# A change to a kernel

A Trainium2 kernel in Tile for eight cores. Each change is traced through the code before it is run; then its result is given, and at the end why.

## The inputs

From the reference program:

~~~python
D_MODEL = 1024
BATCH = 1
SEQ = 512
DEPTH = 2
N_MIXERS = 2
N_CONV = (DEPTH + 1) // 2
N_ATTN = DEPTH // 2
CONV_WIDTH = 31
N_HEADS = 8
HEAD_DIM = D_MODEL // (2 * N_HEADS)
V_DIM = 2 * HEAD_DIM
Q_BLOCK = 128
NUM_BUCKETS = 32
MAX_EXACT = NUM_BUCKETS // 2
MAX_DISTANCE = 128
D_FF = int(math.ceil(8 * D_MODEL / 3 / 256) * 256)
PLE_DIM = 256
EPS = 1e-6
kernel_name = "hybrid_conformer_diffattn_trunk"
_drawn_inputs = setup_float32
def setup_float32(seed: int = 0) -> dict:
    key = jax.random.key(0)
    ks = iter(jax.random.split(key, 64))
    f32 = jnp.float32
    def nrm(shape, scale):
        return jax.random.normal(next(ks), shape, f32) * scale
    def gain(shape):
        return 1.0 + nrm(shape, 0.05)
    D = D_MODEL
    return {
        "x": nrm((BATCH, SEQ, D), 1.0),
        "p": nrm((DEPTH, BATCH, SEQ, PLE_DIM), 1.0),
        "conv_norm_g": gain((N_CONV, D)),
        "conv_w_pw1": nrm((N_CONV, D, 2 * D), D ** -0.5),
        "conv_b_pw1": nrm((N_CONV, 2 * D), 0.02),
        "conv_dw_w": nrm((N_CONV, CONV_WIDTH, D), CONV_WIDTH ** -0.5),
        "conv_dw_b": nrm((N_CONV, D), 0.02),
        "conv_ln_g": gain((N_CONV, D)),
        "conv_ln_b": nrm((N_CONV, D), 0.02),
        "conv_w_pw2": nrm((N_CONV, D, D), D ** -0.5),
        "conv_b_pw2": nrm((N_CONV, D), 0.02),
        "attn_norm_g": gain((N_ATTN, D)),
        "attn_w_qkv": nrm((N_ATTN, D, 3 * D), D ** -0.5),
        "attn_q_norm_g": gain((N_ATTN, HEAD_DIM)),
        "attn_k_norm_g": gain((N_ATTN, HEAD_DIM)),
        "attn_lambda_q1": nrm((N_ATTN, HEAD_DIM), 0.1),
        "attn_lambda_k1": nrm((N_ATTN, HEAD_DIM), 0.1),
        "attn_lambda_q2": nrm((N_ATTN, HEAD_DIM), 0.1),
        "attn_lambda_k2": nrm((N_ATTN, HEAD_DIM), 0.1),
        "attn_sub_norm_g": gain((N_ATTN, V_DIM)),
        "attn_w_o": nrm((N_ATTN, D, D), D ** -0.5),
        "rel_bias": nrm((NUM_BUCKETS, N_HEADS), 0.5),
        "ffn_norm_g": gain((DEPTH, D)),
        "ffn_w_gate": nrm((DEPTH, D, D_FF), D ** -0.5),
        "ffn_w_up": nrm((DEPTH, D, D_FF), D ** -0.5),
        "ffn_w_down": nrm((DEPTH, D_FF, D), D_FF ** -0.5),
        "ple_norm_g": gain((DEPTH, D)),
        "ple_w_gate": nrm((DEPTH, D, D), D ** -0.5),
        "ple_w_proj": nrm((DEPTH, PLE_DIM, D), PLE_DIM ** -0.5),
    }
def setup_float32(seed=0):
    import zlib
    import numpy as np
    out = dict(_drawn_inputs(seed))
    spreads = {}
    factors = {'conv_b_pw1': 3.077,
     'conv_ln_b': 3.371,
     'attn_q_norm_g': 3.123,
     'attn_k_norm_g': 3.233,
     'attn_lambda_k1': 2.939,
     'attn_lambda_k2': 4.573,
     'attn_sub_norm_g': 2.749,
     'ple_norm_g': 5.69}
    for name, (base, spread) in spreads.items():
        noise = np.random.default_rng([zlib.crc32(name.encode()), seed]).standard_normal(out[name].shape)
        drawn = base * np.exp(spread * noise) if base else spread * noise
        out[name] = __import__('jax').numpy.asarray(drawn.astype(out[name].dtype))
    for name, factor in factors.items():
        out[name] = (out[name] * factor).astype(out[name].dtype)
    return out
def setup_inputs():
    return {k: jnp.asarray(v).astype(jnp.bfloat16) for k, v in setup_float32(0).items()}
~~~

## The kernel

This version passes the check below.

~~~python
import contextlib
import math
import numpy as np
import concourse.bass as bass
from concourse import mybir
from concourse.masks import make_identity
AF = mybir.ActivationFunctionType
ALU = mybir.AluOpType
AX = mybir.AxisListType
BF = mybir.dt.bfloat16
F32 = mybir.dt.float32
H = mybir.dt.float16
I32 = mybir.dt.int32
MAGIC = 1597463007.0
RC = (1.876339316563275, -1.251581544281001, 0.37524306284942643)
G = [list(range(8))]
A8 = ("core_a", "core_b", "hbm")
EPS = 1e-6
LINIT = 0.8 - 0.6 * math.exp(-0.3 * 1)
NEG = -1.0e30
def input_shard_spec():
    return {
        "p": (None, None, A8, None),
        "conv_dw_w": (None, None, A8),
        "conv_dw_b": (None, A8),
        "rel_bias": (None, A8),
        "ffn_w_gate": (None, None, A8),
        "ffn_w_up": (None, None, A8),
        "ffn_w_down": (None, A8, None),
    }
def _onehot():
    n = np.arange(0, 512)
    nf = np.maximum(n, 1).astype(np.float32)
    large = 16 + (np.log(nf / np.float32(16)) / np.float32(math.log(8.0)) * np.float32(16)).astype(np.int32)
    large = np.minimum(large, 31)
    bucket = np.where(n < 16, n, large)
    oh = np.zeros((33, 640), np.float32)
    for i in range(640):
        d = 511 - i
        oh[bucket[d] if d >= 0 else 32, i] = 1.0
    import ml_dtypes
    return oh.astype(ml_dtypes.bfloat16)
def _bc(ap, n):
    return bass.AP(tensor=ap.tensor, offset=ap.offset, ap=[list(a) for a in ap.ap] + [[0, n]])
def _bcmid(ap, n):
    a = [list(x) for x in ap.ap]
    return bass.AP(tensor=ap.tensor, offset=ap.offset, ap=[a[0], [0, n]] + a[1:])
def kernel(tc, ins, outs):
    nc = tc.nc
    E = mybir.EngineType
    V, S, P, T = nc.vector, nc.scalar, nc.gpsimd, nc.tensor
    out = outs[0]
    with contextlib.ExitStack() as es:
        wp = es.enter_context(tc.sbuf_pool(name="w", bufs=1))
        ap_ = es.enter_context(tc.sbuf_pool(name="act", bufs=1))
        tp = es.enter_context(tc.sbuf_pool(name="tmp", bufs=2))
        pp = es.enter_context(tc.psum_pool(name="ps", bufs=8))
        dp = es.enter_context(tc.tile_pool(name="dr", bufs=1, space=bass.MemoryType.DRAM))
        def bank(shape=(128, 512), dt=F32):
            return pp.tile(list(shape), dt, name="bank", tag="bank")
        def dep_on(inst, dep, cls=mybir.DependencyClass.Sync):
            if dep is not None:
                tc.add_manual_dep(
                    inst.ins, dep.ins.name, mybir.DependencyInfo(cls, mybir.DependencyReason.DATA), reason="order"
                )
        def load(dst, src, dep=None):
            i = nc.sync.dma_start(out=dst, in_=src if isinstance(src, bass.AP) else src[:])
            dep_on(i, dep)
            return i
        SETS = {"exp": "natural_log_exp_and_others", "silu": "silu_and_others"}
        NOSYNC = mybir.DependencyClass.NoSync
        act_state = {"pre": S.preload_act_table_set(SETS["silu"]), "users": []}
        def act_set(name):
            pre = S.preload_act_table_set(SETS[name])
            for u in act_state["users"]:
                dep_on(pre, u, NOSYNC)
            act_state.update(pre=pre, users=[])
        def act(dst, src, func, **kw):
            i = S.activation(dst, src, func, **kw)
            if func in (AF.Ln, AF.Exp, AF.Silu, AF.Tanh):
                dep_on(i, act_state["pre"], NOSYNC)
                act_state["users"].append(i)
            return i
        pid = nc.sync.partition_id()
        early = wp.tile([128, 8, 1024], BF, name="early", tag="wpg")
        xt = [early[:, i, :] for i in range(4)]
        rA = wp.tile([128, 128], BF, name="rowsA")
        rB = wp.tile([128, 128], BF, name="rowsB")
        rC = wp.tile([8, 128], BF, name="rowsC")
        V.memset(rA[:], 0.0)
        rows = {"dw": 0, "db": 31, "lg": 32, "lb": 40, "b2": 48}
        def v8(a):
            return a.rearrange("(k c) -> k c", c=128)
        def xload(i):
            load(xt[i], ins["x"][0][i * 128 : (i + 1) * 128, :])
        xload(0)
        load(rC[:], v8(ins["conv_norm_g"][0]))
        xload(1), xload(2), xload(3)
        pw1 = wp.tile([128, 8, 2, 128], BF, name="pw1", tag="wpp")
        w1v = ins["conv_w_pw1"][0].rearrange("(k p) (t c) -> p k t c", p=128, t=2)
        brep = wp.tile([1, 2, 128], BF, name="brep")
        for t in range(2):
            load(pw1[:, :, t, :], w1v[:, :, t, bass.ds(pid * 128, 128)])
        for t in range(2):
            load(brep[:, t, :], ins["conv_b_pw1"][0:1, t * 1024 : (t + 1) * 1024][:, bass.ds(pid * 128, 128)])
        load(rA[0:31, :], ins["conv_dw_w"][0])
        load(rA[31:32, :], ins["conv_dw_b"])
        load(rA[32:40, :], v8(ins["conv_ln_g"][0]))
        load(rA[40:48, :], v8(ins["conv_ln_b"][0]))
        load(rA[48:56, :], v8(ins["conv_b_pw2"][0]))
        xs = wp.tile([64, 1024], BF, name="xs")
        load(xs[:], ins["x"][0][bass.ds(pid * 64, 64), :])
        ident = wp.tile([128, 128], BF, name="ident")
        make_identity(nc, ident[:])
        identh = wp.tile([128, 128], H, name="identh")
        anti = wp.tile([128, 128], BF, name="anti")
        P.memset(anti[:], 0.0)
        P.affine_select(
            out=anti[:], in_=anti[:], compare_op=ALU.not_equal, fill=1.0, base=-127, pattern=[[1, 128]], channel_multiplier=1
        )
        id32 = wp.tile([128, 32], H, name="id32")
        def late_consts():
            for q in range(4):
                act(id32[q * 32 : q * 32 + 32, :], ident[q * 32 : q * 32 + 32, q * 32 : q * 32 + 32], AF.Copy)
            act(identh[:], ident[:], AF.Copy)
        warm = wp.tile([128, 512], BF, name="warm")
        V.memset(warm[:], 0.0)
        def spin(n, w=512):
            b = bank()
            for _ in range(n):
                T.matmul(b[:, 0:w], warm[:, 0:128], warm[:, 0:w], start=True, stop=True)
        bones = wp.tile([128, 128], BF, name="bones")
        P.memset(bones[:], 0.0)
        P.memset(bones[0:64, 0:64], 1.0)
        P.memset(bones[64:128, 64:128], 1.0)
        epst = wp.tile([128, 1], F32, name="epst")
        P.memset(epst[:], EPS)
        onesb = wp.tile([1, 128], BF, name="onesb")
        V.memset(onesb[:], 1.0)
        ones = wp.tile([128, 128], BF, name="ones")
        V.memset(ones[:], 1.0)
        onesh = wp.tile([128, 128], H, name="onesh")
        V.memset(onesh[:], 1.0)
        def rsqrt(dst, src, n, scale, bias=None):
            l = tp.tile([128, n], F32, name=f"ln{n}")
            act(l[:], src, AF.Ln, scale=scale, bias=epst[:] if bias is None else bias)
            return act(dst, l[:], AF.Exp, scale=-0.5)
        def vrsqrt(dst, v, n):
            y = tp.tile([128, n], F32, name=f"rsy{n}")
            V.tensor_scalar(y[:].bitcast(I32), v.bitcast(I32), -0.5, MAGIC, ALU.mult, ALU.add)
            t = tp.tile([128, n], F32, name=f"rst{n}")
            c = tp.tile([128, n], F32, name=f"rsc{n}")
            V.tensor_tensor(t[:], y[:], v, ALU.mult)
            V.tensor_tensor(t[:], t[:], y[:], ALU.mult)
            V.scalar_tensor_tensor(c[:], t[:], RC[1] / RC[2], t[:], ALU.add, ALU.mult)
            V.tensor_scalar(c[:], c[:], RC[2], RC[0], ALU.mult, ALU.add)
            V.tensor_tensor(dst, y[:], c[:], ALU.mult)
        vec = wp.tile([128, 128], F32, name="vecA")
        vech = wp.tile([128, 128], H, name="vecAh")
        vcg = wp.tile([128, 8], F32, name="vcg")
        def cv(nm, n=8):
            return vec[:, rows[nm] : rows[nm] + n]
        def cvh(nm, n=8):
            return vech[:, rows[nm] : rows[nm] + n]
        upad = ap_.tile([128, 544], H, name="upad")
        V.memset(upad[:, 0:30], 0.0)
        brepf = ap_.tile([128, 2, 128], BF, name="brepf")
        wdg = ap_.tile([128, 31, 32], H, name="wdg")
        xTs = [ap_.tile([128, 8, 128], H, name=f"xT{i}", tag=["rcv0", "rcv2", "rcv4", "ev0True"][i]) for i in range(4)]
        sx = ap_.tile([128, 4], F32, name="sx")
        rx = ap_.tile([128, 4], F32, name="rx")
        def xstat(i):
            j = tp.tile([128, 1024], BF, name="sqx", tag="vq")
            act(j[:], xt[i], AF.Square, accum_out=sx[:, i : i + 1])
        def xprep(i):
            b = bank((128, 8, 128), BF)
            for k in range(8):
                T.transpose(b[:, k, :], xt[i][:, k * 128 : (k + 1) * 128], ident[:])
            for f in range(2):
                sl = slice(4 * f, 4 * f + 4)
                V.tensor_tensor(xTs[i][:, sl, :], b[:, sl, :], _bc(vcg[:, sl], 128), ALU.mult)
        def glu_mm(hv):
            ps = bank((128, 2, 256))
            for q in range(2):
                for k in range(8):
                    T.matmul(
                        ps[:, q, :],
                        xTs[2 * hv + q][:, k, :],
                        pw1[:, k, :, :].rearrange("p t c -> p (t c)"),
                        start=(k == 0),
                        stop=(k == 7),
                    )
            return ps
        def glu(hv, ps):
            ag = tp.tile([128, 2, 2, 128], F32, name="ag", tag="rq")
            for q in range(2):
                V.scalar_tensor_tensor(
                    ag[:, q, :, :].rearrange("p t c -> p (t c)"),
                    ps[:, q, :],
                    rx[:, 2 * hv + q : 2 * hv + q + 1],
                    brepf[:].rearrange("p t c -> p (t c)"),
                    ALU.mult,
                    ALU.add,
                )
            t = tp.tile([128, 2, 128], H, name="sgx")
            act(t[:], ag[:, :, 1, :], AF.Tanh, scale=0.5)
            u = tp.tile([128, 2, 128], H, name="u")
            V.scalar_tensor_tensor(u[:], t[:], 1.0, ag[:, :, 0, :], ALU.add, ALU.mult)
            return u
        def glu_tr(hv, u):
            b = bank((128, 256), H)
            for q in range(2):
                T.transpose(b[:, q * 128 : (q + 1) * 128], u[:, q, :], identh[:])
            V.tensor_copy(upad[:, 30 + 256 * hv : 286 + 256 * hv], b[:])
        def conv(hv):
            sl = slice(256 * hv, 256 * hv + 256)
            for t in range(8):
                for i in range(4):
                    for j in range(4):
                        tap = j * 8 + t
                        if tap > 30:
                            continue
                        T.matmul(
                            pcs[i][j * 32 : j * 32 + 32, sl],
                            wdg[i * 32 : i * 32 + 32, tap, :],
                            upad[i * 32 : i * 32 + 32, tap + 256 * hv : tap + 256 * hv + 256],
                            start=(t == 0),
                            stop=(t == (6 if j == 3 else 7)),
                            skip_group_check=True,
                        )
        def conv_out(hv):
            sl = slice(256 * hv, 256 * hv + 256)
            for i in range(4):
                if i % 2:
                    V.tensor_copy(parts[i][:, sl], pcs[i][:, sl])
                else:
                    act(parts[i][:, sl], pcs[i][:, sl], AF.Copy)
        def conv_sum(hv):
            sl = slice(256 * hv, 256 * hv + 256)
            for i in range(4):
                T.matmul(pc[i * 32 : i * 32 + 32, sl], id32[:], parts[i][:, sl], start=True, stop=True, skip_group_check=True)
            h = 256 * hv
            V.tensor_scalar(cs[:, h : h + 128], pc[:, h : h + 128], 0.5, cv("db", 1), ALU.mult, ALU.add)
            act(cs[:, h + 128 : h + 256], pc[:, h + 128 : h + 256], AF.Identity, scale=0.5, bias=cv("db", 1))
        cs = ap_.tile([128, 512], H, name="cs")
        h0 = ap_.tile([128, 8, 64], F32, name="h0")
        parts = [ap_.tile([128, 512], H, name=f"part{i}", tag=["snd0", "snd2", "snd4", "hid"][i]) for i in range(4)]
        front = tc.manual_schedule(engines={E.Activation, E.DVE, E.PE})
        front.__enter__()
        spin(6)
        b = bank((128, 8), BF)
        T.transpose(b[:], rC[:], ident[0:8, 0:8])
        V.tensor_copy(vcg[:], b[:])
        for i in range(4):
            xstat(i)
            xprep(i)
            spin(2)
        vx = ap_.tile([128, 4], F32, name="vx")
        V.tensor_scalar(vx[:], sx[:], 1.0 / 1024, EPS, ALU.mult, ALU.add)
        vrsqrt(rx[:], vx[:], 4)
        late_consts()
        spin(6)
        pa = glu_mm(0)
        b = bank((128, 256))
        T.matmul(b[:], onesb[:], brep[:].rearrange("p t c -> p (t c)"), start=True, stop=True)
        act(brepf[:].rearrange("p t c -> p (t c)"), b[:], AF.Copy)
        b = bank((128, 128), BF)
        T.transpose(b[:], rA[:], ident[:])
        act(vech[:], b[:], AF.Copy)
        act(vec[:], b[:], AF.Copy)
        P.tensor_tensor(wdg[:], _bcmid(id32[:], 31), _bc(cvh("dw", 31), 32), ALU.mult)
        pg = glu_mm(1)
        ua = glu(0, pa)
        spin(2)
        glu_tr(0, ua)
        ub = glu(1, pg)
        pcs = [bank() for _ in range(4)]
        conv(0)
        glu_tr(1, ub)
        conv_out(0)
        conv(1)
        pc = bank()
        conv_sum(0)
        conv_out(1)
        conv_sum(1)
        pt = bank((128, 8, 64), BF)
        for k in range(8):
            T.transpose(pt[:, k, :], xs[:, k * 128 : (k + 1) * 128], ident[0:64, 0:64])
        V.tensor_tensor(h0[:], pt[:], _bc(cv("b2"), 64), ALU.add)
        front.__exit__(None, None, None)
        def wload(name, src, k, n, dep, chunk=2):
            tag = {"wo": "pw2", "pw2": "pw2"}.get(name, name.rstrip("01"))
            t = wp.tile([128, k, n], BF, name=name, tag=tag)
            sv = src[0 : k * 128, :].rearrange("(k p) n -> p k n", p=128)
            for a in range(0, k, chunk):
                load(t[:, a : a + chunk, :], sv[:, a : a + chunk, :], dep)
            return t
        pw2 = wload("pw2", ins["conv_w_pw2"][0], 8, 1024, None)
        cr = ap_.tile([128, 8, 64], H, name="cr")
        def a2a(dst, src):
            with tc.collective(replica_groups=G, shared_outs=[dst], sems=1) as cc:
                inc = cc.remote_dma_broadcast_einops(dst, src, remote_sem=cc.sems[0], rearrange="R p S f -> S p R f")
                cc.wait_inc(cc.sems[0], inc, acquire=[dst])
        a2a(cr[:], cs[:].rearrange("p (s f) -> p s f", s=8))
        def sum_bcast(ps, src, w=None):
            for k in range(8):
                i = T.matmul(ps, (w or ones)[:], src[:, k, :], start=(k == 0), stop=(k == 7))
            return i
        def ffn_weights(l, dep, dep2):
            wg = wload(f"wg{l}", ins["ffn_w_gate"][l], 8, 352, dep, 8)
            wu = wload(f"wu{l}", ins["ffn_w_up"][l], 8, 352, dep, 8)
            wd = wp.tile([128, 3, 1024], BF, name=f"wd{l}", tag="wd")
            load(wd[:, 0:2, :], ins["ffn_w_down"][l][0:256, :].rearrange("(k p) n -> p k n", p=128), dep2)
            load(wd[0:96, 2, :], ins["ffn_w_down"][l][256:352, :], dep2)
            return wg, wu, wd
        pm1 = bank((128, 64))
        first = sum_bcast(pm1[:], cr, onesh)
        sqc = tp.tile([128, 8, 64], BF, name="sq")
        act(sqc[:, 0:4, :], cr[:, 0:4, :], AF.Square)
        V.tensor_tensor(sqc[:, 4:8, :], cr[:, 4:8, :], cr[:, 4:8, :], ALU.mult)
        pm2 = bank((128, 64))
        sum_bcast(pm2[:], sqc)
        ffw = [ffn_weights(0, first, first), None]
        P.memset(rB[:], 0.0)
        load(rB[0:8, :], v8(ins["attn_norm_g"][0]), first)
        load(rB[8:24, :], ins["ffn_norm_g"][:].rearrange("l (k c) -> (l k) c", c=128))
        load(rB[24:40, :], ins["ple_norm_g"][:].rearrange("l (k c) -> (l k) c", c=128))
        for c in range(2):
            load(rB[40:41, c * 64 : c * 64 + 64], ins["attn_q_norm_g"])
            load(rB[41:42, c * 64 : c * 64 + 64], ins["attn_k_norm_g"])
        load(rB[42:43, :], ins["attn_sub_norm_g"])
        for i, nm in enumerate(["q1", "k1", "q2", "k2"]):
            load(rB[64 + i : 65 + i, 0:64], ins[f"attn_lambda_{nm}"])
        mu = ap_.tile([128, 64], H, name="mu")
        V.tensor_scalar(mu[:], pm1[:], 1.0 / 1024, None, ALU.mult)
        m2 = ap_.tile([128, 64], F32, name="m2")
        V.scalar_tensor_tensor(m2[:], pm1[:], 1.0 / 1024, mu[:], ALU.mult, ALU.mult)
        vv = ap_.tile([128, 64], F32, name="vv")
        V.scalar_tensor_tensor(vv[:], pm2[:], 1.0 / 1024, m2[:], ALU.mult, ALU.subtract)
        V.tensor_scalar(vv[:], vv[:], 0.0, EPS, ALU.max, ALU.add)
        rl = ap_.tile([128, 64], H, name="rl")
        xg = ap_.tile([128, 8, 64], H, name="xg")
        V.tensor_tensor(xg[:], cr[:], _bcmid(mu[:], 8), ALU.subtract)
        vrsqrt(rl[:], vv[:], 64)
        ys = ap_.tile([128, 8, 64], H, name="ys")
        for hf in range(2):
            sl = slice(hf * 4, hf * 4 + 4)
            y = tp.tile([128, 4, 64], H, name="y")
            V.tensor_tensor(y[:], xg[:, sl, :], _bcmid(rl[:], 4), ALU.mult)
            for k in range(4):
                kk = 4 * hf + k
                V.tensor_scalar(y[:, k, :], y[:, k, :], cv("lg")[:, kk : kk + 1], cv("lb")[:, kk : kk + 1], ALU.mult, ALU.add)
            act(ys[:, sl, :], y[:], AF.Silu)
        vecB = wp.tile([128, 128], F32, name="vecB")
        pv = bank((128, 128), BF)
        T.transpose(pv[:], rB[:], ident[:])
        V.tensor_copy(vecB[:], pv[:])
        def gB(o, n=8):
            return vecB[:, o : o + n]
        NP = 4
        def proj_resid(w, a, hres, nm):
            h = ap_.tile([128, 8, 64], F32, name=nm)
            for j in range(NP):
                ps = bank((128, 2, 64))
                for d in range(2):
                    for k in range(8):
                        dd = 2 * j + d
                        T.matmul(ps[:, d, :], w[:, k, dd * 128 : (dd + 1) * 128], a[:, k, :], start=(k == 0), stop=(k == 7))
                sl = slice(2 * j, 2 * j + 2)
                V.tensor_tensor(h[:, sl, :], ps[:], hres[:, sl, :], ALU.add)
            return h
        def norm_send(h, g, nm, want_v=False):
            hg = [ap_.tile([128, 2, 64], H, name=f"{nm}hg{j}", tag=f"hg{j}") for j in range(NP)]
            ev = [ap_.tile([128, 8, 2, 64], H, name=f"{nm}ev{j}", tag=f"ev{j}{nm != 'at'}") for j in range(NP)]
            sq = tp.tile([128, 8, 64], BF, name="sq")
            for j in range(NP):
                sl = slice(2 * j, 2 * j + 2)
                V.tensor_tensor(hg[j][:], h[:, sl, :], _bc(g[:, sl], 64), ALU.mult)
                act(sq[:, sl, :], h[:, sl, :], AF.Square)
            pm = bank((128, 64))
            sum_bcast(pm[:], sq)
            nst = 2 if want_v else 1
            st = ap_.tile([128, nst, 64], H, name=nm + "st")
            v = tp.tile([128, 64], F32, name="vst")
            V.tensor_scalar(v[:], pm[:], 1.0 / 1024, EPS, ALU.mult, ALU.add)
            if want_v:
                V.tensor_scalar(st[:, 1, :].bitcast(BF), v[:], 64.0 * EPS, None, ALU.mult)
            vrsqrt(st[:, 0, :], v[:], 64)
            est = ap_.tile([128, 8, nst, 64], H, name=nm + "est")
            with tc.collective(replica_groups=G, shared_outs=[e[:] for e in ev] + [est[:]], sems=NP + 1) as cc:
                incs = []
                for j in range(NP):
                    incs.append(
                        cc.remote_dma_broadcast_einops(ev[j][:], hg[j][:], remote_sem=cc.sems[j], repeat="R p d t -> S p R d t")
                    )
                incs.append(
                    cc.remote_dma_broadcast_einops(est[:], st[:], remote_sem=cc.sems[NP], repeat="R p d t -> S p R d t")
                )
                for j in range(NP):
                    cc.wait_inc(cc.sems[j], incs[j], acquire=[ev[j][:]])
                cc.wait_inc(cc.sems[NP], incs[NP], acquire=[est[:]])
            return ev, est
        def rhs(ev, k):
            return ev[k // 2][:, :, k % 2, :]
        def tok(t):
            return t.rearrange("p (r t) -> p r t", r=8)
        def ple_weights(l, dep):
            pt = wp.tile([64, 256], BF, name=f"p{l}")
            load(pt[:], ins["p"][l][0], dep)
            wpp = wload(f"wpp{l}", ins["ple_w_proj"][l], 2, 1024, dep)
            wpg = wload(f"wpg{l}", ins["ple_w_gate"][l], 8, 1024, dep)
            return wpg, wpp, pt
        def ple_proj(l, w):
            _, wpp, pt = w
            b = bank((128, 2, 64), BF)
            for k in range(2):
                T.transpose(b[:, k, :], pt[:, k * 128 : (k + 1) * 128], ident[0:64, 0:64])
            pT = ap_.tile([128, 2, 64], BF, name=f"pT{l}")
            V.tensor_copy(pT[:], b[:])
            ps = bank((128, 8, 64))
            for d in range(8):
                for k in range(2):
                    T.matmul(ps[:, d, :], wpp[:, k, d * 128 : (d + 1) * 128], pT[:, k, :], start=(k == 0), stop=(k == 1))
            pr = ap_.tile([128, 8, 64], H, name=f"pr{l}")
            V.tensor_scalar(pr[:], ps[:], 0.5, None, ALU.mult)
            return pr
        PIECES = [(0, 2), (2, 4), (4, 6), (6, 7), (7, 8)]
        def ffn_ple(l, h, ev, est, hook, odt):
            wg, wu, wd = ffw[l]
            rb = est[:, :, 0, :]
            hid = ap_.tile([128, 3, 512], H, name=f"hid{l}", tag="hid")
            M = [128, 128, 96]
            for m in range(3):
                mm = M[m]
                a, b = bank(), bank()
                for k in range(8):
                    for w, ps in ((wg, a), (wu, b)):
                        first = T.matmul(
                            tok(ps[0:mm, :]), w[:, k, m * 128 : m * 128 + mm], rhs(ev, k), start=(k == 0), stop=(k == 7)
                        )
                if m == 0:
                    w_ple = hook(first)
                gn = tp.tile([128, 512], H, name="gn")
                V.tensor_tensor(tok(gn[0:mm, :]), tok(a[0:mm, :]), rb[0:mm], ALU.mult)
                sg = tp.tile([128, 512], H, name="sg")
                act(sg[0:mm, :], gn[0:mm, :], AF.Silu)
                un = tp.tile([128, 512], H, name="un")
                V.tensor_tensor(tok(un[0:mm, :]), tok(b[0:mm, :]), rb[0:mm], ALU.mult)
                V.tensor_tensor(hid[0:mm, m, :], un[0:mm, :], sg[0:mm, :], ALU.mult)
            snd = [ap_.tile([128, b - a, 512], H, name=f"snd{l}{a}", tag=f"snd{a}") for a, b in PIECES]
            rcv = [ap_.tile([128, 8, b - a, 64], H, name=f"rcv{l}{a}", tag=f"rcv{a}") for a, b in PIECES]
            for half in range(2):
                bk = [bank() for _ in range(4)]
                for ks in ((0, 1), (2,)) if half == 0 else ((0, 1, 2),):
                    for dd in range(4):
                        d = half * 4 + dd
                        for k in ks:
                            T.matmul(
                                bk[dd][:],
                                wd[0 : M[k], k, d * 128 : (d + 1) * 128],
                                hid[0 : M[k], k, :],
                                start=(k == 0),
                                stop=(k == 2),
                            )
                for dd in range(4):
                    d = half * 4 + dd
                    pi = [i for i, (a, b) in enumerate(PIECES) if a <= d < b][0]
                    o = snd[pi][:, d - PIECES[pi][0], :]
                    if d == 7:
                        V.tensor_copy(o[:, 0:256], bk[dd][:, 0:256])
                        act(o[:, 256:512], bk[dd][:, 256:512], AF.Copy)
                    elif d % 2:
                        V.tensor_copy(o, bk[dd][:])
                    else:
                        act(o, bk[dd][:], AF.Copy)
            with tc.collective(replica_groups=G, shared_outs=[r[:] for r in rcv], sems=len(PIECES)) as cc:
                incs = [
                    cc.remote_dma_broadcast_einops(
                        rcv[j][:],
                        snd[j][:].rearrange("p d (s t) -> p d s t", s=8),
                        remote_sem=cc.sems[j],
                        rearrange="R p d S t -> S p R d t",
                    )
                    for j in range(len(PIECES))
                ]
                for j in range(len(PIECES)):
                    cc.wait_inc(cc.sems[j], incs[j], acquire=[rcv[j][:]])
            pr = ple_proj(l, w_ple)
            wpg = w_ple[0]
            h2 = ap_.tile([128, 8, 64], F32, name=f"h2{l}", tag="h2")
            hp = ap_.tile([128, 8, 64], F32, name=f"hp{l}", tag="hp")
            hg = ap_.tile([128, 8, 64], H, name=f"phg{l}", tag="phg")
            sq = tp.tile([128, 8, 64], BF, name="sq")
            pz = [bank((128, 4, 64)) for _ in range(2)]
            pm = bank((128, 64))
            g = gB(24 + 8 * l)
            for j, (a, b) in enumerate(PIECES):
                ps = bank((128, 2, 64))
                sl = slice(a, b)
                for r in range(8):
                    T.matmul(ps[:, 0 : b - a, :], identh[:], rcv[j][:, r, :, :], start=(r == 0), stop=(r == 7))
                V.tensor_tensor(h2[:, sl, :], ps[:, 0 : b - a, :], h[:, sl, :], ALU.add)
                V.tensor_tensor(hg[:, sl, :], h2[:, sl, :], _bc(g[:, sl], 64), ALU.mult)
                act(sq[:, sl, :], h2[:, sl, :], AF.Square)
                for k in range(a, b):
                    T.matmul(pm[:], ones[:], sq[:, k, :], start=(k == 0), stop=(k == 7))
                for k in range(a, b):
                    for d in range(8):
                        T.matmul(
                            pz[d // 4][:, d % 4, :],
                            wpg[:, k, d * 128 : (d + 1) * 128],
                            hg[:, k, :],
                            start=(k == 0 and d % 4 == 0),
                            stop=(k == 7),
                            skip_group_check=True,
                        )
                V.tensor_tensor(hp[:, sl, :], h2[:, sl, :], pr[:, sl, :], ALU.add)
            rz = tp.tile([128, 64], F32, name="rz")
            vz = tp.tile([128, 64], F32, name="vst")
            V.tensor_scalar(vz[:], pm[:], 1.0 / 1024, EPS, ALU.mult, ALU.add)
            vrsqrt(rz[:], vz[:], 64)
            h3 = ap_.tile([128, 8, 64], odt, name=f"h3{l}")
            for hf in range(2):
                sl = slice(hf * 4, hf * 4 + 4)
                z = tp.tile([128, 4, 64], H, name="z")
                V.tensor_tensor(z[:], pz[hf][:], _bcmid(rz[:], 4), ALU.mult)
                t = tp.tile([128, 4, 64], H, name="zt")
                act(t[:], z[:], AF.Tanh, scale=0.5)
                q = tp.tile([128, 4, 64], H, name="zq")
                V.tensor_tensor(q[:], t[:], pr[:, sl, :], ALU.mult)
                V.tensor_tensor(h3[:, sl, :], q[:], hp[:, sl, :], ALU.add)
            return h3
        h1 = proj_resid(pw2, ys, h0, "h1")
        ev, est = norm_send(h1, gB(8), "f0")
        att = {}
        def hook0(dep):
            w = ple_weights(0, dep)
            wq = wp.tile([128, 8, 3, 128], BF, name="wqkv")
            sv = ins["attn_w_qkv"][0].rearrange("(k p) (t c) -> p k t c", p=128, t=3)
            for t in range(3):
                load(wq[:, :, t, :], sv[:, :, t, bass.ds(pid * 128, 128)], dep)
            att["wq"] = wq
            oh = wp.tile([33, 640], BF, name="oh")
            load(oh[:], nc.inline_tensor(_onehot(), name="onehot_dist")[:])
            tab = wp.tile([33, 1], BF, name="tab")
            V.memset(tab[:], NEG)
            load(tab[0:32, :], ins["rel_bias"])
            rv = wp.tile([1, 640], BF, name="rv")
            for a, n in ((0, 512), (512, 128)):
                b = bank((1, 512))
                T.matmul(b[:, 0:n], tab[:], oh[:, a : a + n], start=True, stop=True)
                V.tensor_copy(rv[:, a : a + n], b[:, 0:n])
            rvd = dp.tile([640], BF, name="rvd")
            load(rvd[:].unsqueeze(0), rv[:])
            tb = wp.tile([128, 512], BF, name="tb")
            rva = rvd[:]
            load(tb[:], bass.AP(tensor=rva.tensor, offset=rva.offset, ap=[[1, 128], [1, 512]]))
            att["tb"] = tb
            lp = wp.tile([64, 2], F32, name="lp")
            V.tensor_tensor(lp[:, 0:1], vecB[0:64, 64:65], vecB[0:64, 65:66], ALU.mult)
            V.tensor_tensor(lp[:, 1:2], vecB[0:64, 66:67], vecB[0:64, 67:68], ALU.mult)
            att["lp"] = lp
            return w
        h3 = ffn_ple(0, h1, ev, est, hook0, F32)
        ev, est = norm_send(h3, gB(0), "at", want_v=True)
        act_set("exp")
        onesf = wp.tile([64, 128], F32, name="onesf")
        V.memset(onesf[:], 1.0)
        pl = bank((128, 2))
        T.matmul(pl[:], onesf[:], att["lp"][:], start=True, stop=True)
        el = wp.tile([128, 2], F32, name="el")
        act(el[:], pl[:], AF.Exp)
        coef = wp.tile([128, 2], F32, name="coef")
        V.memset(coef[:, 0:1], 1.0)
        V.tensor_scalar(coef[:, 1:2], el[:, 1:2], el[:, 0:1], -LINIT, ALU.subtract, ALU.add)
        gq = wp.tile([128, 1], F32, name="gq")
        V.tensor_scalar(gq[:], gB(40, 1), 0.125, None, ALU.mult)
        gk = gB(41, 1)
        gs = wp.tile([128, 1], F32, name="gs")
        V.tensor_scalar(gs[:], gB(42, 1), 1.0 - LINIT, None, ALU.mult)
        wq, tb = att["wq"], att["tb"]
        pq, pk, pvv = bank(), bank(), bank()
        for k in range(8):
            for ps, t in ((pq, 0), (pk, 1)):
                first = T.matmul(tok(ps[:]), wq[:, k, t, :], rhs(ev, k), start=(k == 0), stop=(k == 7))
        wo = wload("wo", ins["attn_w_o"][0], 8, 1024, first)
        ffw[1] = ffn_weights(1, first, first)
        evr = ap_.tile([1, 8, 64], BF, name="evr")
        V.tensor_copy(evr[:], est[0:1, :, 1, :].bitcast(BF))
        qk = []
        for ps, g, nm in ((pq, gq[:], "q"), (pk, gk, "k")):
            sq = tp.tile([128, 512], BF, name="sqq")
            act(sq[:], ps[:], AF.Square)
            b = bank()
            T.matmul(b[:], ones[0:1, :], evr[:].rearrange("p r t -> p (r t)"), start=True, stop=False)
            T.matmul(b[:], bones[:], sq[:], start=False, stop=True)
            r = tp.tile([128, 512], F32, name="rq")
            rsqrt(r[:], b[:], 512, 1.0 / 64, 0.0)
            n = ap_.tile([128, 512], H, name=nm + "n")
            V.scalar_tensor_tensor(n[:], ps[:], g, r[:], ALU.mult, ALU.mult)
            qk.append(n)
        for k in range(8):
            T.matmul(tok(pvv[:]), wq[:, k, 2, :], rhs(ev, k), start=(k == 0), stop=(k == 7))
        qn, kn = qk
        vT = ap_.tile([128, 512], H, name="vT")
        V.tensor_tensor(tok(vT[:]), tok(pvv[:]), est[:, :, 0, :], ALU.mult)
        lg = {}
        def logits(qt):
            n = (qt + 1) * 128
            for c in range(2):
                b = bank()
                T.matmul(b[:, 0:n], anti[:], tb[:, 512 - n : 512], start=True, stop=False)
                T.matmul(
                    b[:, 0:n],
                    qn[c * 64 : c * 64 + 64, qt * 128 : qt * 128 + 128],
                    kn[c * 64 : c * 64 + 64, 0:n],
                    start=False,
                    stop=True,
                )
                lg[qt, c] = b
        po = {}
        on = ap_.tile([128, 512], H, name="on")
        pr_ = {}
        def soft(qt):
            n = (qt + 1) * 128
            nm = tp.tile([128, 2], F32, name="nm")
            sm = tp.tile([128, 2], F32, name="sm")
            es_ = []
            for c in range(2):
                b = lg[qt, c]
                V.tensor_reduce(nm[:, c : c + 1], b[:, 0:n], AX.X, ALU.max, negate=True)
                e = tp.tile([128, 512], H, name=f"e{c}")
                act(e[:, 0:n], b[:, 0:n], AF.Exp, bias=nm[:, c : c + 1], accum_out=sm[:, c : c + 1])
                es_.append(e)
            ri = tp.tile([128, 2], F32, name="ri")
            V.reciprocal(ri[:], sm[:])
            dg = []
            for c in range(2):
                d = tp.tile([128, 128], H, name=f"dg{c}")
                V.tensor_scalar(d[:], identh[:], ri[:, c : c + 1], coef[:, c : c + 1], ALU.mult, ALU.mult)
                dg.append(d)
            pr_[qt] = (es_, dg)
        def combine(qt):
            es_, dg = pr_[qt]
            wps = bank((128, 4, 128))
            for kt in range(qt + 1):
                for c in range(2):
                    T.matmul(wps[:, kt, :], es_[c][:, kt * 128 : kt * 128 + 128], dg[c][:], start=(c == 0), stop=(c == 1))
            ws = tp.tile([128, 4, 128], H, name="ws")
            if qt % 2:
                act(ws[:, 0 : qt + 1, :], wps[:, 0 : qt + 1, :], AF.Copy)
            else:
                V.tensor_copy(ws[:, 0 : qt + 1, :], wps[:, 0 : qt + 1, :])
            if qt // 2 not in po:
                po[qt // 2] = bank((128, 256))
            for kt in range(qt + 1):
                T.matmul(
                    po[qt // 2][:, (qt % 2) * 128 : (qt % 2) * 128 + 128],
                    vn[:, kt, :],
                    ws[:, kt, :],
                    start=(kt == 0),
                    stop=(kt == qt),
                )
        def subnorm(hf):
            p_ = po[hf]
            sq = tp.tile([128, 256], BF, name="sqo")
            act(sq[:], p_[:], AF.Square)
            b = bank((128, 256))
            T.matmul(b[:], ones[:], sq[:], start=True, stop=True)
            r = tp.tile([128, 256], F32, name="ro")
            rsqrt(r[:], b[:], 256, 1.0 / 128)
            V.scalar_tensor_tensor(on[:, hf * 256 : hf * 256 + 256], p_[:], gs[:], r[:], ALU.mult, ALU.mult)
        logits(3)
        b = bank((128, 4, 128), H)
        for i in range(4):
            T.transpose(b[:, i, :], vT[:, i * 128 : (i + 1) * 128], identh[:])
        vn = ap_.tile([128, 4, 128], H, name="vn")
        V.tensor_copy(vn[:], b[:])
        soft(3)
        logits(2)
        soft(2)
        combine(3)
        logits(1)
        soft(1)
        combine(2)
        logits(0)
        soft(0)
        subnorm(1)
        combine(1)
        combine(0)
        subnorm(0)
        orc = ap_.tile([128, 8, 64], H, name="orc")
        a2a(orc[:], on[:].rearrange("p (s f) -> p s f", s=8))
        act_set("silu")
        h4 = proj_resid(wo, orc, h3, "h4")
        ev, est = norm_send(h4, gB(16), "f1")
        h6 = ffn_ple(1, h4, ev, est, lambda dep: ple_weights(1, dep), BF)
        falls = []
        fts = []
        for j in range(NP):
            b = bank((64, 256), BF)
            for k in range(2):
                T.transpose(b[:, k * 128 : (k + 1) * 128], h6[:, 2 * j + k, :], ident[:])
            ft = ap_.tile([64, 256], BF, name=f"ft{j}", tag=["snd0", "snd2", "snd4", "hid"][j])
            V.tensor_copy(ft[:], b[:])
            fts.append(ft)
            falls.append(wp.tile([64, 8, 256], BF, name=f"fall{j}", tag=["wg", "wu", "wd", "pw2"][j])[:])
        with tc.collective(replica_groups=G, shared_outs=falls, sems=NP) as cc:
            incs = [
                cc.remote_dma_broadcast_einops(falls[j], fts[j][:], remote_sem=cc.sems[j], repeat="R p f -> S p R f")
                for j in range(NP)
            ]
            for j in range(NP):
                cc.wait_inc(cc.sems[j], incs[j], acquire=[falls[j]])
        for j in range(NP):
            nc.sync.dma_start(
                out=out[0].rearrange("(r p) f -> p r f", r=8)[:, :, j * 256 : (j + 1) * 256], in_=falls[j]
            )
~~~

## The check

Each version is built for the chip and then run in the instruction-level simulator with its race detector on. The run must end, and the outputs must be finite and agree with the reference within bounds. A version can fail by a data race, a semaphore race, a deadlock, NaN or inf, wrong values, a read of memory that it has not written, or a refusal by the build. The simulator fills memory that was never written with NaN and refuses most reads of bytes that still belong to an earlier tile. Tile gives a tile its slot at its first write; tiles of one tag take their slots in the order in which the code first writes them, while other ready work may be reordered; a deadlock over slots is found when the kernel is built.

## Change 1, to the kernel above

~~~diff
--- before.py
+++ after.py
@@ -162,8 +162,8 @@
             return vec[:, rows[nm] : rows[nm] + n]
         def cvh(nm, n=8):
             return vech[:, rows[nm] : rows[nm] + n]
-        upad = ap_.tile([128, 544], H, name="upad")
-        V.memset(upad[:, 0:30], 0.0)
+        upad = [ap_.tile([128, 288], H, name=f"upad{i}") for i in range(2)]
+        V.memset(upad[0][:, 0:30], 0.0)
         brepf = ap_.tile([128, 2, 128], BF, name="brepf")
         wdg = ap_.tile([128, 31, 32], H, name="wdg")
         xTs = [ap_.tile([128, 8, 128], H, name=f"xT{i}", tag=["rcv0", "rcv2", "rcv4", "ev0True"][i]) for i in range(4)]
@@ -179,41 +179,40 @@
             for f in range(2):
                 sl = slice(4 * f, 4 * f + 4)
                 V.tensor_tensor(xTs[i][:, sl, :], b[:, sl, :], _bc(vcg[:, sl], 128), ALU.mult)
-        def glu_mm(hv):
-            ps = bank((128, 2, 256))
-            for q in range(2):
-                for k in range(8):
-                    T.matmul(
-                        ps[:, q, :],
-                        xTs[2 * hv + q][:, k, :],
-                        pw1[:, k, :, :].rearrange("p t c -> p (t c)"),
-                        start=(k == 0),
-                        stop=(k == 7),
-                    )
+        def glu_mm(q):
+            ps = bank((128, 256))
+            for k in range(8):
+                T.matmul(
+                    ps[:],
+                    xTs[q][:, k, :],
+                    pw1[:, k, :, :].rearrange("p t c -> p (t c)"),
+                    start=(k == 0),
+                    stop=(k == 7),
+                )
             return ps
-        def glu(hv, ps):
-            ag = tp.tile([128, 2, 2, 128], F32, name="ag", tag="rq")
-            for q in range(2):
-                V.scalar_tensor_tensor(
-                    ag[:, q, :, :].rearrange("p t c -> p (t c)"),
-                    ps[:, q, :],
-                    rx[:, 2 * hv + q : 2 * hv + q + 1],
-                    brepf[:].rearrange("p t c -> p (t c)"),
-                    ALU.mult,
-                    ALU.add,
-                )
-            t = tp.tile([128, 2, 128], H, name="sgx")
-            act(t[:], ag[:, :, 1, :], AF.Tanh, scale=0.5)
-            u = tp.tile([128, 2, 128], H, name="u")
-            V.scalar_tensor_tensor(u[:], t[:], 1.0, ag[:, :, 0, :], ALU.add, ALU.mult)
+        def glu(q, ps):
+            ag = tp.tile([128, 2, 128], F32, name="ag", tag="rq")
+            V.scalar_tensor_tensor(
+                ag[:].rearrange("p t c -> p (t c)"),
+                ps[:],
+                rx[:, q : q + 1],
+                brepf[:].rearrange("p t c -> p (t c)"),
+                ALU.mult,
+                ALU.add,
+            )
+            t = tp.tile([128, 128], H, name="sgx")
+            act(t[:], ag[:, 1, :], AF.Tanh, scale=0.5)
+            u = tp.tile([128, 128], H, name="u")
+            V.scalar_tensor_tensor(u[:], t[:], 1.0, ag[:, 0, :], ALU.add, ALU.mult)
             return u
-        def glu_tr(hv, u):
-            b = bank((128, 256), H)
-            for q in range(2):
-                T.transpose(b[:, q * 128 : (q + 1) * 128], u[:, q, :], identh[:])
-            V.tensor_copy(upad[:, 30 + 256 * hv : 286 + 256 * hv], b[:])
+        def glu_tr(q, u):
+            b = bank((128, 128), H)
+            T.transpose(b[:], u[:], identh[:])
+            o = 30 + 128 * (q % 2)
+            V.tensor_copy(upad[q // 2][:, o : o + 128], b[:])
+            if q == 1:
+                act(upad[1][:, 0:30], b[:, 98:128], AF.Copy)
         def conv(hv):
-            sl = slice(256 * hv, 256 * hv + 256)
             for t in range(8):
                 for i in range(4):
                     for j in range(4):
@@ -221,30 +220,29 @@
                         if tap > 30:
                             continue
                         T.matmul(
-                            pcs[i][j * 32 : j * 32 + 32, sl],
+                            pcs[hv][i // 2][j * 32 : j * 32 + 32, i % 2, :],
                             wdg[i * 32 : i * 32 + 32, tap, :],
-                            upad[i * 32 : i * 32 + 32, tap + 256 * hv : tap + 256 * hv + 256],
+                            upad[hv][i * 32 : i * 32 + 32, tap : tap + 256],
                             start=(t == 0),
                             stop=(t == (6 if j == 3 else 7)),
                             skip_group_check=True,
                         )
         def conv_out(hv):
-            sl = slice(256 * hv, 256 * hv + 256)
+            V.tensor_copy(parts[hv][0][:], pcs[hv][0][:])
+            act(parts[hv][1][:], pcs[hv][1][:], AF.Copy)
+        def conv_sum(hv):
+            pc = bank((128, 256))
             for i in range(4):
-                if i % 2:
-                    V.tensor_copy(parts[i][:, sl], pcs[i][:, sl])
-                else:
-                    act(parts[i][:, sl], pcs[i][:, sl], AF.Copy)
-        def conv_sum(hv):
-            sl = slice(256 * hv, 256 * hv + 256)
-            for i in range(4):
-                T.matmul(pc[i * 32 : i * 32 + 32, sl], id32[:], parts[i][:, sl], start=True, stop=True, skip_group_check=True)
+                T.matmul(pc[i * 32 : i * 32 + 32, :], id32[:], parts[hv][i // 2][:, i % 2, :], start=True, stop=True, skip_group_check=True)
             h = 256 * hv
-            V.tensor_scalar(cs[:, h : h + 128], pc[:, h : h + 128], 0.5, cv("db", 1), ALU.mult, ALU.add)
-            act(cs[:, h + 128 : h + 256], pc[:, h + 128 : h + 256], AF.Identity, scale=0.5, bias=cv("db", 1))
+            V.tensor_scalar(cs[:, h : h + 128], pc[:, 0:128], 0.5, cv("db", 1), ALU.mult, ALU.add)
+            act(cs[:, h + 128 : h + 256], pc[:, 128:256], AF.Identity, scale=0.5, bias=cv("db", 1))
         cs = ap_.tile([128, 512], H, name="cs")
         h0 = ap_.tile([128, 8, 64], F32, name="h0")
-        parts = [ap_.tile([128, 512], H, name=f"part{i}", tag=["snd0", "snd2", "snd4", "hid"][i]) for i in range(4)]
+        parts = [
+            [ap_.tile([128, 2, 256], H, name=f"part{hv}{i}", tag=["snd0", "snd2", "snd4", "hid"][2 * hv + i]) for i in range(2)]
+            for hv in range(2)
+        ]
         front = tc.manual_schedule(engines={E.Activation, E.DVE, E.PE})
         front.__enter__()
         spin(6)
@@ -259,29 +257,34 @@
         V.tensor_scalar(vx[:], sx[:], 1.0 / 1024, EPS, ALU.mult, ALU.add)
         vrsqrt(rx[:], vx[:], 4)
         late_consts()
-        spin(6)
-        pa = glu_mm(0)
+        spin(5)
         b = bank((128, 256))
         T.matmul(b[:], onesb[:], brep[:].rearrange("p t c -> p (t c)"), start=True, stop=True)
         act(brepf[:].rearrange("p t c -> p (t c)"), b[:], AF.Copy)
+        g0 = glu_mm(0)
         b = bank((128, 128), BF)
         T.transpose(b[:], rA[:], ident[:])
         act(vech[:], b[:], AF.Copy)
         act(vec[:], b[:], AF.Copy)
         P.tensor_tensor(wdg[:], _bcmid(id32[:], 31), _bc(cvh("dw", 31), 32), ALU.mult)
-        pg = glu_mm(1)
-        ua = glu(0, pa)
-        spin(2)
-        glu_tr(0, ua)
-        ub = glu(1, pg)
-        pcs = [bank() for _ in range(4)]
+        g1 = glu_mm(1)
+        u0 = glu(0, g0)
+        g2 = glu_mm(2)
+        glu_tr(0, u0)
+        u1 = glu(1, g1)
+        glu_tr(1, u1)
+        g3 = glu_mm(3)
+        u2 = glu(2, g2)
+        u3 = glu(3, g3)
+        pcs = [[bank((128, 2, 256)) for _ in range(2)] for _ in range(2)]
         conv(0)
-        glu_tr(1, ub)
+        glu_tr(2, u2)
+        glu_tr(3, u3)
         conv_out(0)
         conv(1)
-        pc = bank()
         conv_sum(0)
         conv_out(1)
+        spin(1)
         conv_sum(1)
         pt = bank((128, 8, 64), BF)
         for k in range(8):
@@ -306,8 +309,8 @@
             for k in range(8):
                 i = T.matmul(ps, (w or ones)[:], src[:, k, :], start=(k == 0), stop=(k == 7))
             return i
-        def ffn_weights(l, dep, dep2):
-            wg = wload(f"wg{l}", ins["ffn_w_gate"][l], 8, 352, dep, 8)
+        def ffn_weights(l, dep, dep2, dep0=None):
+            wg = wload(f"wg{l}", ins["ffn_w_gate"][l], 8, 352, dep0, 8)
             wu = wload(f"wu{l}", ins["ffn_w_up"][l], 8, 352, dep, 8)
             wd = wp.tile([128, 3, 1024], BF, name=f"wd{l}", tag="wd")
             load(wd[:, 0:2, :], ins["ffn_w_down"][l][0:256, :].rearrange("(k p) n -> p k n", p=128), dep2)
@@ -322,7 +325,7 @@
         sum_bcast(pm2[:], sqc)
         ffw = [ffn_weights(0, first, first), None]
         P.memset(rB[:], 0.0)
-        load(rB[0:8, :], v8(ins["attn_norm_g"][0]), first)
+        load(rB[0:8, :], v8(ins["attn_norm_g"][0]))
         load(rB[8:24, :], ins["ffn_norm_g"][:].rearrange("l (k c) -> (l k) c", c=128))
         load(rB[24:40, :], ins["ple_norm_g"][:].rearrange("l (k c) -> (l k) c", c=128))
         for c in range(2):
@@ -343,14 +346,14 @@
         V.tensor_tensor(xg[:], cr[:], _bcmid(mu[:], 8), ALU.subtract)
         vrsqrt(rl[:], vv[:], 64)
         ys = ap_.tile([128, 8, 64], H, name="ys")
-        for hf in range(2):
-            sl = slice(hf * 4, hf * 4 + 4)
-            y = tp.tile([128, 4, 64], H, name="y")
-            V.tensor_tensor(y[:], xg[:, sl, :], _bcmid(rl[:], 4), ALU.mult)
-            for k in range(4):
-                kk = 4 * hf + k
-                V.tensor_scalar(y[:, k, :], y[:, k, :], cv("lg")[:, kk : kk + 1], cv("lb")[:, kk : kk + 1], ALU.mult, ALU.add)
-            act(ys[:, sl, :], y[:], AF.Silu)
+        yn = [tp.tile([128, 4, 64], H, name=f"y{hf}") for hf in range(2)]
+        for hf in (1, 0):
+            V.tensor_tensor(yn[hf][:], xg[:, 4 * hf : 4 * hf + 4, :], _bcmid(rl[:], 4), ALU.mult)
+        for k in range(4, 8):
+            act(ys[:, k, :], yn[1][:, k - 4, :], AF.Silu, scale=cv("lg")[:, k : k + 1], bias=cv("lb")[:, k : k + 1])
+        for k in range(4):
+            V.tensor_scalar(yn[0][:, k, :], yn[0][:, k, :], cv("lg")[:, k : k + 1], cv("lb")[:, k : k + 1], ALU.mult, ALU.add)
+        act(ys[:, 0:4, :], yn[0][:], AF.Silu)
         vecB = wp.tile([128, 128], F32, name="vecB")
         pv = bank((128, 128), BF)
         T.transpose(pv[:], rB[:], ident[:])
@@ -584,7 +587,7 @@
             for ps, t in ((pq, 0), (pk, 1)):
                 first = T.matmul(tok(ps[:]), wq[:, k, t, :], rhs(ev, k), start=(k == 0), stop=(k == 7))
         wo = wload("wo", ins["attn_w_o"][0], 8, 1024, first)
-        ffw[1] = ffn_weights(1, first, first)
+        ffw[1] = ffn_weights(1, first, first, first)
         evr = ap_.tile([1, 8, 64], BF, name="evr")
         V.tensor_copy(evr[:], est[0:1, :, 1, :].bitcast(BF))
         qk = []
~~~

### Trace

**Step 1. The hunks in order.**
- `upad` becomes two `[128, 288]` fp16 tiles; only `upad[0][:, 0:30]` is zeroed.
- `glu_mm`, `glu`, `glu_tr` work per 128-token tile `q`: one bank each, with smaller `ag`, `sgx`, `u`. `glu_tr(1)` also fills `upad[1][:, 0:30]` on the Scalar engine.
- `conv` writes `pcs[hv][i // 2][j * 32 : j * 32 + 32, i % 2, :]`, where it wrote `pcs[i][j * 32 : ..., sl]`.
- `conv_out` makes one whole-bank copy per engine; `conv_sum` allocates its own `pc`; `parts` is regrouped under the same four tags.
- The front's instruction order changes.
- `wg0` and the first `rB` load lose their dependency on `first`.
- LayerNorm scaling of k = 4..7 moves into Silu's `scale` and `bias`; tiles are named `y0`, `y1`.

**Step 2. Does each conv window hold the right tokens?** `upad[0]` has zeros at 0..29, tokens 0..127 at 30..157 (q=0) and 128..255 at 158..285 (q=1). The read `tap : tap + 256` ends at 286 for tap 30, so columns 286 and 287 are never read. For the second half, `act(upad[1][:, 0:30], b[:, 98:128], AF.Copy)` takes the last 30 columns of the tile holding tokens 128..255, hence tokens 226..255. Tokens 256..511 follow at column 30. Output token 256 with tap 30 reads column 30, token 256; with tap 0 it reads column 0, token 226. The old padded buffer gave the same pairs. Every column read is written before `conv(1)` in program order.

**Step 3. Is the new PSUM read in `glu_tr(1)` legal?** Vector and Scalar both read bank `b`; Tile serialises a same-bank pair of two engines within a tensor. The Scalar read starts at byte 196, a multiple of two, which the Trainium skill's PSUM page allows for reads. Closed.

**Step 4. Can slots deadlock in the manual order?** Around the convs the tiles in first-write order are g2, tr0, tr1, g3, `pcs[0][0]`, `pcs[0][1]`, tr2, tr3, `pcs[1][0]`, `pcs[1][1]`, then `pc`. At `conv(1)` at most g2, g3, four `pcs` and two transposes could be live: eight. But `glu(2)` and `glu(3)` produce u2 and u3, which tr2 and tr3 need, so g2 and g3 are already read by then, and tr0 and tr1 earlier still. `u` has two slots: u2 needs u0's, freed by tr0; u3 needs u1's, freed by tr1; both transposes precede g3 on the tensor queue. `ag` under `rq` rotates likewise. No cycle appears.

**Step 5. What does the conv write, matmul by matmul?** The loops are t outermost, then i, then j. Take hv=0, j=0, on `pcs[0][0]`, a `[128, 2, 256]` fp32 tile: 2048 bytes per partition, exactly one bank.
- t=0, i=0, tap 0: partitions 0..31, columns 0..255, `start=(t == 0)` true. Bits of quadrant 0 in the bank are cleared, those of columns 0..255 set, data overwritten.
- t=0, i=1, tap 0: the same partitions 0..31, columns 256..511, start again true.

Does this second start touch the first group? The Trainium skill's PSUM page states that a start matmul clears the written-bits of the whole 2 KiB bank on the quadrants it writes, whichever columns it names, and leaves the data. So the bits of columns 0..255 in quadrant 0 become clear.
- t=1, i=0, tap 1: start false, bits clear, so it overwrites. The tap 0 product is lost.
- t=1, i=1, tap 1: columns 256..511 still carry their bits, so it adds correctly.
- t=2 to t=7: both column ranges have bits set, so both add.

**Step 6. How far does this reach?** For j=1, 2, 3 the lost taps are 8, 16, 24. Row group i=2 shares `pcs[0][1]` with i=3 and loses the same taps; `pcs[1]` repeats it for the second half. Thus channels 0..31 and 64..95 of each core's 128 miss taps 0, 8, 16 and 24 at every token; the others are right. `skip_group_check=True` keeps the group check from objecting. Before the change each i had its own bank, and the two halves were sequential groups, so the clear came after the first half had finished.

**Step 7. Is the error large?** Four of 31 similarly scaled taps are about 13 percent of the variance on half the channels, so roughly a third of the amplitude there. All eight cores are affected, and LayerNorm over all 1024 channels, pw2 and both later blocks carry it on. All values remain finite, since overwriting leaves an ordinary partial sum.

**Step 8. Does bank sharing also collide?** i=0 and i=1 are different 32-row tiles, both writing bank `pcs[0][0]`, quadrant j. The PSUM page says row tiles may not access one bank at the same time and that software must order them; Tile gives two tensor instructions queue order only. (t=0, i=0, j=0) and (t=0, i=1, j=0) are four instructions apart on disjoint sub-arrays, so they can overlap. That is a second fault on silicon. Whether the race detector marks two writes of one in-order queue is not visible in the printed lines.

**Step 9. Regrouped sums.** `conv_sum` reads `parts[hv][i // 2][:, i % 2, :]` and writes `pc[i * 32 : i * 32 + 32, :]`. Quadrants differ by i, each with its own start, so no group disturbs another, and the mapping matches `conv`. `pc[:, 0:128]` and `pc[:, 128:256]` replace offsets from `h` correctly.

**Step 10. Loads and LayerNorm.** `wg0` enters an unused `wg` slot, so it needs no order behind `first`; `wg1` keeps its dependency through `dep0`. The `rB` load follows the memset by tracked overlap. Silu with `[128, 1]` fp32 `scale` and `bias` computes func(scale·in + bias), as the skill's ScalarE page states. `ys` is fully covered: 4..7 one by one, 0..3 together. The separate y tags add about 1 KiB, and the smaller `u` and `sgx` give back as much.

**Step 11. Weighing.** The cleared bits act on every schedule, because matmuls run in program order and the t, i, j nesting is fixed. The row-tile collision depends on timing and on the detector, so it ranks second. The forecast is a run that ends with finite outputs that differ from the reference, with a reported bank conflict as the main alternative.

Verdict before the run: it gives wrong values (chance of passing: 4 in 100).

### Result

The version failed with a data race.

~~~text
concourse.bass_interp.WorkerRaceCondition: Worker process crashed during simulation: 1 (exit code 1), 2 (exit code 1), 3 (exit code 1), 4 (exit code 1), 5 (exit code 1), 6 (exit code 1), 7 (exit code 1), 8 (exit code 1)
Worker 1 raised bass_rust.PsumBankConflict: PSUM bank conflict (core 0): PE WRITE(bank_353) and the earlier PE WRITE(bank_353) both use PSUM bank 1, partitions 0-31, and nothing orders them: the earlier instruction is PE instruction #178 and engine PE is only synchronized with PE instructions through #160. PSUM collision: two Tensor Engine matmuls from different row tiles (stationary operands at SBUF partitions 0 and 32, tiling mode 32x32) write the same PSUM bank quadrant (partitions 0-31 and 0-31) without ordering. The PE array runs different row tiles of one tiling mode concurrently; on trn [cut]
Prior Instruction I-357 :  PE Matmult wait:S[DVE_88]>=31 out=[dt.float32@bank_353_set:[[512, 32], [1, 256]]] in=[dt.float16@upad0_163_set:[[288, 32], [1, 256]], dt.float16@wdg_167_set:[[992, 32], [1, 32]]] start_tensor_calc=True stop_tensor_calc=False tile_size=(32, 32) tile_position=(0, 0) ldweights=False  layer=timed_kernel
Current Instruction I-361 :  PE Matmult out=[dt.float32@bank_353_set+256:[[512, 32], [1, 256]]] in=[dt.float16@upad0_163_set+9216:[[288, 32], [1, 256]], dt.float16@wdg_167_set+31744:[[992, 32], [1, 32]]] start_tensor_calc=True stop_tensor_calc=False tile_size=(32, 32) tile_position=(32, 0) ldweights=False  layer=timed_kernel
Prior Instruction Traceback:
File "kernel.py", line 280, in kernel
conv(0)
File "kernel.py", line 222, in conv
T.matmul(
~~~

## Trying a fix

Step 8 found this race: I-357 (i=0) and I-361 (i=1), row tiles 0 and 32, write bank_353, partitions 0-31, unordered. Step 5's cleared bits share the cause. Each i needs its own bank in each half; that cures both and keeps the halves separate.

~~~diff
--- before.py
+++ after.py
@@ -221,5 +221,5 @@
                             continue
                         T.matmul(
-                            pcs[hv][i // 2][j * 32 : j * 32 + 32, i % 2, :],
+                            pcs[hv][i][j * 32 : j * 32 + 32, :],
                             wdg[i * 32 : i * 32 + 32, tap, :],
                             upad[hv][i * 32 : i * 32 + 32, tap : tap + 256],
@@ -229,6 +229,10 @@
                         )
         def conv_out(hv):
-            V.tensor_copy(parts[hv][0][:], pcs[hv][0][:])
-            act(parts[hv][1][:], pcs[hv][1][:], AF.Copy)
+            for i in range(4):
+                o = parts[hv][i // 2][:, i % 2, :]
+                if i < 2:
+                    V.tensor_copy(o, pcs[hv][i][:])
+                else:
+                    act(o, pcs[hv][i][:], AF.Copy)
         def conv_sum(hv):
             pc = bank((128, 256))
@@ -277,5 +281,5 @@
         u2 = glu(2, g2)
         u3 = glu(3, g3)
-        pcs = [[bank((128, 2, 256)) for _ in range(2)] for _ in range(2)]
+        pcs = [[bank((128, 256)) for _ in range(4)] for _ in range(2)]
         conv(0)
         glu_tr(2, u2)
~~~

Different row tiles no longer meet in a bank, and each start clears only its own group's bits. The new risk is the count: the two halves take all eight bank slots at conv(1). The GLU and transpose banks are read before that, and conv_out(0) frees four before conv_sum(0) needs pc, so no cycle appears. The LayerNorm lines and the earlier wg0 load, which the crash likely hid, remain a smaller risk. Chance of passing: 87 in 100.

The patched version passed the check.

The run confirms that the conflict is gone and that the values, the `wg0` load and the Silu scaling agree together; the patched version was not run on a chip, and no hunk was tested alone. The patch cures the fault and adds no order between row tiles. It gives up the change's two whole-bank copies per half for four half-bank copies, and uses eight conv banks instead of four.

## Why change 1 failed

The deciding rule is in the message and in the Trainium skill's PSUM page: different row tiles of one tiling mode may not write one bank × quadrant together, and software must order them. Disjoint columns do not help. Before the change `pcs[i]` gave each row group its own bank. A chip would be harmed: that page measured error 1004 for such writes at four or more fp32 columns per matmul, and each matmul here has 256.

The trace in hindsight. Step 8 found the exact pair and cited the right rule. Step 11 then ranked it second, because it "depends on timing and on the detector". That was assumed.

The missing order does not depend on timing: the loop nest is fixed, and nothing but queue order stands between the two writes on any schedule. The check runs with its race detector on, and the conflict, raised at the second write, ended the run before any output was compared. So it came ahead of wrong values.

Steps 5 and 6 hold as code reading. No run shows that value error by itself.

To carry over. When a change packs matmuls with stationary operands at different 32-row starts into one PSUM bank, check that writes to the same quadrant are ordered by more than the tensor queue. If they are not, and the matmuls are of one tiling mode, forecast the bank conflict ahead of any wrong value it accompanies.
